# A change to a kernel

A Trainium2 kernel in raw Bass. Each change is traced through the code before it is run; then its result is given, and at the end why.

## The inputs

From the reference program:

~~~python
D_MODEL = 1024
BATCH = 1
SEQ = 256
DEPTH = 1
MLA_HEADS = 8
QK_NOPE = 64
QK_ROPE = 32
QK_HEAD = QK_NOPE + QK_ROPE
V_HEAD = 64
Q_LORA = 256
KV_LORA = 128
ROPE_THETA = 10000.0
Q_BLOCK = 128
CONV_GROUPS = 8
CONV_WIDTH = 512
CONV_K = 3
N_EXPERTS = 32
TOP_K = 4
D_FF = D_MODEL
SWIGLU_LIMIT = 7.0
SWIGLU_ALPHA = 1.702
EXPERT_BLOCK = 256
EPS = 1e-6
IN_SIZES = (Q_LORA, KV_LORA, QK_ROPE, CONV_WIDTH, CONV_WIDTH, CONV_WIDTH, D_MODEL, D_MODEL)
IN_COLS = sum(IN_SIZES)
IN_SPLITS = tuple(int(s) for s in np.cumsum(IN_SIZES)[:-1])
kernel_name = 'hybrid_mla_shortconv_moe_encoder'
_drawn_inputs = setup_inputs
def setup_inputs(seed: int = 0) -> dict:
    key = jax.random.key(seed)
    ks = jax.random.split(key, 24)
    L = DEPTH
    def nrm(k, shape, fan_in):
        return jax.random.normal(k, shape, jnp.float32) * fan_in ** -0.5
    def gain(k, n):
        return 1.0 + 0.02 * jax.random.normal(k, (L, n), jnp.float32)
    x = jax.random.normal(ks[0], (BATCH, SEQ, D_MODEL), jnp.float32)
    offs = jax.random.randint(ks[1], (BATCH, 1), 0, 1024, dtype=jnp.int32)
    positions = jnp.arange(SEQ, dtype=jnp.int32)[None, :] + offs
    return {
        'x': x,
        'positions': positions,
        'norm1_g': gain(ks[2], D_MODEL),
        'w_in': nrm(ks[3], (L, D_MODEL, IN_COLS), D_MODEL),
        'q_a_norm_g': gain(ks[4], Q_LORA),
        'kv_a_norm_g': gain(ks[5], KV_LORA),
        'w_uq': nrm(ks[6], (L, Q_LORA, MLA_HEADS * QK_HEAD), Q_LORA),
        'w_ukv': nrm(ks[7], (L, KV_LORA, MLA_HEADS * (QK_NOPE + V_HEAD)), KV_LORA),
        'q_norm_g': gain(ks[8], QK_HEAD),
        'k_norm_g': gain(ks[9], QK_HEAD),
        'conv_w': nrm(ks[10], (L, CONV_K, CONV_WIDTH), CONV_K),
        'w_o_mla': nrm(ks[11], (L, MLA_HEADS * V_HEAD, D_MODEL), MLA_HEADS * V_HEAD),
        'w_o_conv': nrm(ks[12], (L, CONV_WIDTH, D_MODEL), CONV_WIDTH),
        'w_o': nrm(ks[13], (L, D_MODEL, D_MODEL), D_MODEL),
        'norm2_g': gain(ks[14], D_MODEL),
        'router_w': nrm(ks[15], (L, D_MODEL, N_EXPERTS), D_MODEL),
        'router_b': 0.01 * jax.random.normal(ks[16], (L, N_EXPERTS), jnp.float32),
        'expert_w1': nrm(ks[17], (L, N_EXPERTS, D_MODEL, 2 * D_FF), D_MODEL),
        'expert_b1': 0.01 * jax.random.normal(ks[18], (L, N_EXPERTS, 2 * D_FF), jnp.float32),
        'expert_w2': nrm(ks[19], (L, N_EXPERTS, D_FF, D_MODEL), D_FF),
        'expert_b2': 0.01 * jax.random.normal(ks[20], (L, N_EXPERTS, D_MODEL), jnp.float32),
    }
def setup_inputs(seed=0):
    import zlib
    import numpy as np
    out = dict(_drawn_inputs(seed))
    spreads = {}
    factors = {'q_a_norm_g': 8.0,
     'kv_a_norm_g': 6.406,
     'q_norm_g': 8.0,
     'k_norm_g': 8.0,
     'expert_b1': 33.071,
     'expert_b2': 37.858,
     'norm2_g': 3.894,
     'router_b': 5.761}
    for name, (base, spread) in spreads.items():
        noise = np.random.default_rng([zlib.crc32(name.encode()), seed]).standard_normal(out[name].shape)
        drawn = base * np.exp(spread * noise) if base else spread * noise
        out[name] = __import__('jax').numpy.asarray(drawn.astype(out[name].dtype))
    for name, factor in factors.items():
        out[name] = (out[name] * factor).astype(out[name].dtype)
    return out
~~~

## The kernel

This version passes the check below. Parts that the changes do not touch are left out, as marked.

~~~python
import concourse.bass as bass
from concourse import mybir
from contextlib import ExitStack
import numpy as np
D, SEQ, P = 1024, 256, 128
TT, KT = SEQ // P, D // P
HEADS, NOPE, ROPE, VH = 8, 64, 32, 64
QK = NOPE + ROPE
HR = ROPE // 2
QL, KVL, CW = 256, 128, 512
A_COLS = QL + KVL + ROPE
CT = CW // P
# ... lines 13 to 18 stand in the diff
WARM = 10
EPS = 1e-6
THETA = 10000.0
LIMIT, ALPHA = 7.0, 1.702
def build(nc, x, positions, norm1_g, w_in, q_a_norm_g, kv_a_norm_g, w_uq, w_ukv, q_norm_g, k_norm_g,
          conv_w, w_o_mla, w_o_conv, w_o, norm2_g, router_w, router_b, expert_w1, expert_b1,
          expert_w2, expert_b2, out):
    fp32, i32, u32 = mybir.dt.float32, mybir.dt.int32, mybir.dt.uint32
    part32 = mybir.dt.float32r
    ALU, ACT, AX = mybir.AluOpType, mybir.ActivationFunctionType, mybir.AxisListType
    ds = bass.ds
    ctx = ExitStack()
    with ctx:
        def sb(name, cols, dt=fp32, rows=P):
            return ctx.enter_context(nc.sbuf_tensor(name, [rows, cols], dt))
        def sem(name):
            return ctx.enter_context(nc.semaphore(name))
        def view(region, at, *shape, rows=P):
            n = int(np.prod(shape))
            part = region[0:rows, at:at + n]
            if len(shape) == 1:
                return part
            names = "abc"[:len(shape)]
            text = f"p ({' '.join(names)}) -> p {' '.join(names)}"
            return part.rearrange(text, **{c: s for c, s in zip(names[1:], shape[1:])})
        def regions(stack, kind):
            return [stack.enter_context(nc.sbuf_tensor(name + kind, [P, cols], fp32)) for name, cols in (
                ("W1", KT * 2 * FF),
                ("W2", KT * D),
                ("W1B", KT * 2 * FF + SMALL),
# ... lines 49 to 53 left out
        W1_PARTS, W2_PARTS, W1B_PARTS, HT_PARTS, OT_PARTS, YB_PARTS = regions(ctx, "_parts")
        X = sb("X", TT * D)
        H = sb("H", TT * D)
        WA, ATT = W1B[:, 0:9984], W1B[:, 9984:9984 + 9024]
        SM = W1B[:, KT * 2 * FF:]
        w1_sb = view(W1, 0, KT, 2 * FF)
        w2_sb = view(W2, 0, KT, D)
        w_gates = [view(W1, i * 4096, KT, 2, 2 * P) for i in range(KT // 2)]
        w_o_sb = [view(W1, i * 4096, KT, 512) for i in range(2)]
        w_uc = w2_sb
        w_mla = view(W2, 0, CT, D)
        w_cnv = view(W2, CT * D, CT, D)
        w_branch = view(W2, 0, 2 * CT, D)
# ... lines 67 to 69 left out
        w_b = view(WA, 5888, KT, CW)
# ... lines 71 to 77 left out
        x_sb = view(X, 0, TT, D)
        h_sb = view(H, 0, TT, D)
        sq_a = [H[:, 1536:1536 + A_COLS], YB[:, 512:512 + A_COLS]]
        sq_q = [view(H, 768 * t, HEADS, QK) for t in range(TT)]
        sq_k = [view(YB, 512 * t, HEADS, NOPE) for t in range(TT)]
        prob = [view(H, 512 * i, TT, SEQ) for i in range(2)]
        prob_t = [view(H, 1024 + 512 * i, TT, SEQ) for i in range(2)]
        sig = [view(H, 512 * i, 2, SEQ) for i in range(2)]
        gated = [view(H, 1024 + 512 * i, 2, SEQ) for i in range(2)]
        hT = view(HT, 0, KT, SEQ)
        q_sb = view(ATT, 0, TT, HEADS, QK)
        kvx = view(ATT, 1536, TT, HEADS, KVX)
        qT = view(ATT, 4096, HEADS, SEQ)
        kT = view(ATT, 6144, HEADS, SEQ)
        lat = view(ATT, 8192, TT, QL + KVL)
        krg = view(ATT, 8960, TT, ROPE)
        latT = view(OT, 0, 3, SEQ)
# ... lines 95 to 100 stand in the diff
        gates_up = [view(W1B_PARTS, (4 + i) * 2 * FF, KT, 2, P) for i in range(2)]
        gates_low = [view(W1_PARTS, i * 4096, KT, 2, 2 * P) for i in range(KT // 2)]
        branch_up = [view(W1B_PARTS, 6 * 2 * FF + i * FF, 2 * CT, P) for i in range(2)]
        branch_low = view(W2_PARTS, 0, 2 * CT, D)
        mergedT = view(W1B, (KT - 1) * 2 * FF, KT, SEQ)
        w1b_sb = view(W1B, 0, KT, 2 * FF)
        w1_of = (w1b_sb, w1_sb)
        xT = view(HT, 0, KT, P)
        gate_sb, up_sb = HT[:, 1024:1536], HT[:, 1536:2048]
        sg_sb = YB[:, 0:512]
        comb = view(YB, 512, TT, P)
        pick_w = view(YB, 768, TT, P)
        y_sb = view(OT, 0, 2, 512)
        b1_sb = view(SM, 0, 2, 512, rows=2 * EXPERTS)
# ... lines 115 to 132 left out
        before = sb("before", P)
        ones = sb("ones", P)
        slots = sb("slots", CH)
        expert_no = sb("expert_no", TOPK * EXPERTS)
        qg_sb, kg_sb = sb("qg_sb", QK), sb("kg_sb", QK)
        rb_sb = sb("rb_sb", EXPERTS)
        par = ATT[0:32, 0:P]
        pos_i = ATT[0:TT, P:2 * P].bitcast(i32)
        pos_f = ATT[0:TT, 2 * P:3 * P]
        parT = sb("parT", 34)
        invf = sb("invf", HR)
        mhalf = sb("mhalf", 32)
        cos_sb, sin_sb = sb("cos_sb", TT * HR), sb("sin_sb", TT * HR)
        ss, ms, rs = sb("ss", 48), sb("ms", 48), sb("rs", 48)
        rq = sb("rq", 16)
        cmax = sb("cmax", 1)
        cmax_i = sb("cmax_i", 1, i32)
# ... lines 150 to 155 stand in the diff
        uq_in, ukv_in, b_in = sem("uq_in"), sem("ukv_in"), sem("b_in")
        uc_in = [sem(f"uc_in{i}") for i in range(2)]
        gates_in = [sem(f"gates_in{i}") for i in range(4)]
        mla_in, cnv_in = sem("mla_in"), sem("cnv_in")
        wo_in = [sem(f"wo_in{i}") for i in range(2)]
        router_in, b1_in, b2_in = sem("router_in"), sem("b1_in"), sem("b2_in")
        w1_in = [[sem(f"w1{'ab'[a]}_in{k}") for k in range(KT)] for a in range(2)]
        w2_in = [sem(f"w2_in{k}") for k in range(KT)]
        stored = [sem(f"stored{n}") for n in range(2 * TT)]
        consts, consts2 = sem("consts"), sem("consts2")
        pool_step, dve_step = sem("pool_step"), sem("dve_step")
        pos_ready, par_tr, x_sq, ms_ready, rs_ready = (sem(n) for n in ("pos_ready", "par_tr", "x_sq", "ms_ready", "rs_ready"))
        h_ready, h_tr, hT_ready = sem("h_ready"), sem("h_tr"), sem("hT_ready")
        lat_mm, lat_sq, lat_ready, lat_tr, latT_ready = (sem(n) for n in ("lat_mm", "lat_sq", "lat_ready", "lat_tr", "latT_ready"))
        q_mm, kv_mm, q_sq, k_sq, q_out, k_out, v_out = (sem(n) for n in ("q_mm", "kv_mm", "q_sq", "k_sq", "q_out", "k_out", "v_out"))
        rope_ready = sem("rope_ready")
        q_ready, k_ready, q_tr, k_tr, qT_ready, kT_ready = (sem(n) for n in ("q_ready", "k_ready", "q_tr", "k_tr", "qT_ready", "kT_ready"))
        uc_mm, b_mm, c_out, yT_ready = sem("uc_mm"), sem("b_mm"), sem("c_out"), sem("yT_ready")
        s_mm, max_ready, exp_ready, p_norm, p_tr, pT_ready, o_mm, oT_ready = (
# ... lines 175 to 180 stand in the diff
        x1_mm, x1_ready, x1_sq, h2_ready, x1_tr, x1T_ready = (
            sem(n) for n in ("x1_mm", "x1_ready", "x1_sq", "h2_ready", "x1_tr", "x1T_ready"))
        logit_mm, ntop_ready, ew_ready, mask_ready, rank_mm, count_ready = (
            sem(n) for n in ("logit_mm", "ntop_ready", "ew_ready", "mask_ready", "rank_mm", "count_ready"))
        pick0_ready = sem("pick0_ready")
        pick_ready, sel_ready, pickw_ready = sem("pick_ready"), sem("sel_ready"), sem("pickw_ready")
        gathered, xT_ready, w2_used = (sem(n) for n in ("gathered", "xT_ready", "w2_used"))
        w1_used = [sem("w1a_used"), sem("w1b_used")]
        gate_ready, up_ready, esig_ready, prod_ready, act_ready = (
            sem(n) for n in ("gate_ready", "up_ready", "esig_ready", "prod_ready", "act_ready"))
        pass_stored, rank_moved, pickw_tr, comb_ready, act_tr, actT_ready, y_low, y_high, comb_mm, added = (
            sem(n) for n in ("pass_stored", "rank_moved", "pickw_tr", "comb_ready", "act_tr", "actT_ready", "y_low", "y_high", "comb_mm", "added"))
        block = ctx.enter_context(nc.Block())
        def rows(w):
            return w.rearrange("(k p) n -> p k n", p=P)
        @block.sync
        def _(sp):
            for t in range(TT):
                sp.dma_start(x_sb[:, t, :], x[0, t * P:(t + 1) * P, :]).then_inc(x_in[t], 16)
            sp.dma_start(pos_i[:, :], positions[0].rearrange("(t p) -> t p", p=P)).then_inc(pos_in, 16)
            sp.dma_start(par[G1:G1 + 8, :], norm1_g[0].rearrange("(k p) -> k p", p=P)).then_inc(par_in, 16)
            sp.dma_start(par[G2:G2 + 8, :], norm2_g[0].rearrange("(k p) -> k p", p=P)).then_inc(par_in, 16)
            sp.dma_start(par[GL:GL + 2, :], q_a_norm_g[0].rearrange("(k p) -> k p", p=P)).then_inc(par_in, 16)
            sp.dma_start(par[GL + 2:GL + 3, :], kv_a_norm_g[0].rearrange("(k p) -> k p", p=P)).then_inc(par_in, 16)
            sp.dma_start(par[GC:GC + 12, :], conv_w[0].rearrange("w (k p) -> (w k) p", p=P)).then_inc(par_in, 16)
            wi = rows(w_in[0])
            for i in range(2):
                sp.dma_start(w_a[:, 4 * i:4 * i + 4, :], wi[:, 4 * i:4 * i + 4, 0:A_COLS]).then_inc(wa_in[i], 16)
            sp.dma_start(w_uq_sb, rows(w_uq[0])).then_inc(uq_in, 16)
            sp.dma_start(w_ukv_sb, w_ukv[0]).then_inc(ukv_in, 16)
            for i in range(2):
# ... lines 212 to 224 stand in the diff
                def load_w1(j, a, tiles=range(KT), free=False):
                    for k in tiles:
                        if not free:
                            sp.wait_ge(w1_used[a], (j + PAIRS * c) * KT + (k + 1))
                        sp.dma_start(w1_of[a][:, k, :], expert_w1[0, ds(j * 2 + a, 1), k * P:(k + 1) * P, :].rearrange("a p n -> p (a n)")).then_inc(w1_in[a][k], 16)
                def load_w2(j, a):
                    for k in range(KT):
                        sp.wait_ge(w2_used, (j + PAIRS * c) * (2 * KT) + (a * KT + k + 1))
                        sp.dma_start(w2_sb[:, k, :], expert_w2[0, ds(j * 2 + a, 1), k * P:(k + 1) * P, :].rearrange("a p n -> p (a n)")).then_inc(w2_in[k], 16)
                if isinstance(c, int):
                    load_w1(0, 0, range(3), free=True)
                    sp.wait_ge(gate_mm, KT // 2)
                    for i in range(2):
                        sp.dma_start(w_o_sb[i], rows(w_o[0])[:, :, 512 * i:512 * i + 512]).then_inc(wo_in[i], 16)
                    sp.wait_ge(gate_mm, 3 * KT // 4)
# ... lines 240 to 284 left out
            for n in range(2 * TT):
                sp.wait_ge(added, 4 * PAIRS + 1 + n)
                t, cols = n // 2, slice(512 * (n % 2), 512 * (n % 2) + 512)
                sp.dma_start(out[0, t * P:(t + 1) * P, cols], x_sb[:, t, cols]).then_inc(stored[n], 16)
# ... lines 289 to 291 left out
        def _(pool):
            n = [0]
            def link(ins):
                n[0] += 1
                ins.then_inc(pool_step, 1)
# ... lines 297 to 325 left out
            pool.wait_ge(o_mm, HEADS)
            link(pool.memset(rank[:, :, EXPERTS:], -1.0))
            for i in range(2):
                rows_i = slice(i * EXPERTS, (i + 1) * EXPERTS)
                link(pool.memset(half_mask[rows_i, i * CH:(i + 1) * CH], 1.0))
                link(pool.memset(half_mask[rows_i, (1 - i) * CH:(2 - i) * CH], 0.0))
            link(pool.memset(one_hot, 0.0))
            for i in range(2):
                part = one_hot[i * EXPERTS:(i + 1) * EXPERTS, :]
                link(pool.affine_select(out=part, in_=part, compare_op=ALU.not_equal, fill=1.0,
                                        base=0, pattern=[[-1, EXPERTS + 2]], channel_multiplier=1))
            pool.sem_inc(consts2, 1)
            for t in range(TT):
# ... lines 339 to 348 stand in the diff
                    last = act.activation(sq_a[t][:, a:b], bank[4 + 2 * t][:, a:b], ACT.Square, accum_out=ss[:, col:col + 1])
                last.then_inc(lat_sq, 1)
            for t in range(TT):
                act.wait_ge(q_mm, t + 1)
                for i in range(2):
                    last = act.activation(sq_q[t][:, 4 * i:4 * i + 4, :],
                                          bank[2 * t + i][:, 0:4 * QK].rearrange("p (h d) -> p h d", d=QK), ACT.Square)
                last.then_inc(q_sq, 1)
            for t in range(TT):
                act.wait_ge(kv_mm, t + 1)
                for i in range(2):
                    kv = bank[4 + 2 * t + i][:, :].rearrange("p (h d) -> p h d", d=NOPE + VH)
                    last = act.activation(sq_k[t][:, 4 * i:4 * i + 4, :], kv[:, :, 0:NOPE], ACT.Square)
                last.then_inc(k_sq, 1)
                for i in range(2):
                    kv = bank[4 + 2 * t + i][:, :].rearrange("p (h d) -> p h d", d=NOPE + VH)
                    last = act.activation(kvx[:, t, 4 * i:4 * i + 4, QK:KVX], kv[:, :, NOPE:], ACT.Copy)
                last.then_inc(v_out, 1)
            def conv_c(f):
                act.wait_ge(uc_mm, f + 1)
# ... lines 369 to 374 stand in the diff
                act.wait_ge(q_tr, i + 1)
                act.activation(qT[0:QK, 4 * g:4 * g + 4, t * P:(t + 1) * P],
                               bank[4 + i][0:QK, :].rearrange("p (h s) -> p h s", s=P), ACT.Copy).then_inc(qT_ready, 1)
            def head_exp(h):
                act.wait_ge(max_ready, h + 1)
                if h >= 2:
                    act.wait_ge(p_tr, h - 1)
                for t in range(TT):
                    c = TT * h + t
                    last = act.activation(prob[h % 2][:, t, :], bank[4 + h % 2][:, t * SEQ:(t + 1) * SEQ], ACT.Exp,
                                          bias=nm[:, c:c + 1], scale=rq[:, c:c + 1], accum_out=sums[:, c:c + 1])
                last.then_inc(exp_ready, 1)
# ... lines 387 to 395 stand in the diff
                act.activation(prob_t[h % 2], bank[6][:, :].rearrange("p (k s) -> p k s", s=SEQ), ACT.Copy).then_inc(pT_ready, 1)
                if h % 2 == 0 and h:
# ... lines 398 to 411 stand in the diff
                    act.wait_ge(cnv_in, 16)
                if d >= 4:
                    act.wait_ge(y_mm, d - 1)
                upper(branch_up[d % 2], w_branch[:, :, d * P:(d + 1) * P]).then_inc(branch_up_w, 1)
            def gate_sigmoid(d):
                act.wait_ge(gate_mm, d + 1)
                if d >= 2:
                    act.wait_ge(merged, d - 1)
                act.activation(sig[d % 2], bank[2 * (d % 2)][:, :].rearrange("p (g s) -> p g s", s=SEQ), ACT.Sigmoid).then_inc(sig_ready, 1)
            act.wait_ge(o_mm, HEADS)
            act.wait_ge(yT_ready, CT)
            gates_upper(2)
            upper(hT_parts[0], hT).then_inc(hT_up_ready, 1)
            gate_sigmoid(0)
            act.wait_ge(oT_ready, CT)
            upper(ocT_up[:, 0:CT, :], oT)
            upper(ocT_up[:, CT:, :], yT).then_inc(ocT_up_ready, 1)
            gates_upper(3)
            gate_sigmoid(1)
            branches_upper(2)
            for d in range(2, KT):
# ... lines 433 to 435 left out
                if d + 2 < KT:
                    gates_upper(d + 2)
            for i in range(2):
                for t in range(TT):
                    act.wait_ge(x1_ready, 2 * i + t + 1)
                    last = act.activation(h_sb[:, t, 512 * i:512 * i + 512], x_sb[:, t, 512 * i:512 * i + 512], ACT.Square, accum_out=ss[:, 40 + 2 * t + i:41 + 2 * t + i])
                    if i == 1:
                        last.then_inc(x1_sq, 1)
                        act.wait_ge(rs_ready, 6 + t)
                        act.activation(h_sb[:, t, :], x_sb[:, t, :], ACT.Copy, scale=rs[:, 40 + t:41 + t]).then_inc(h2_ready, 1)
# ... lines 446 to 451 left out
            def expert_out(e, a):
                act.wait_ge(act_tr, e + 1)
                act.activation(actT, ATP[:, :].rearrange("p (j s) -> p j s", s=P), ACT.Copy).then_inc(actT_ready, 1)
                act.wait_ge(w2_used, e * KT + 2 * KT)
                act.activation(y_sb[a * CH:(a + 1) * CH, 1, :], YP[CH:P, :], ACT.Copy).then_inc(y_high, 1)
            def two_experts(j, c, last):
# ... lines 458 to 463 left out
                act.activation(comb, CTP[:, 0:SEQ].rearrange("p (t s) -> p t s", s=P), ACT.Copy).then_inc(comb_ready, 1)
# ... lines 465 to 478 left out
        def _(pe):
# ... lines 480 to 495 left out
            for t in range(TT):
                pe.wait_ge(hT_ready, 2 * t + 2)
                for k in range(KT):
                    pe.wait_ge(wa_in[k // 4], 16)
                    last = pe.matmul(bank[4 + 2 * t][:, 0:A_COLS], hT[:, k, t * P:(t + 1) * P], w_a[:, k, :], start=(k == 0), stop=(k == KT - 1))
                last.then_inc(lat_mm, 1)
            for t in range(TT):
                pe.wait_ge(lat_ready, t + 1)
                for k in range(3):
                    last = pe.transpose(bank[5 + 2 * t][:, k * P:(k + 1) * P], lat[:, t, k * P:(k + 1) * P], ident[:, :])
                last.then_inc(lat_tr, 1)
                pe.wait_ge(latT_ready, t + 1)
                pe.wait_ge(uq_in, 16)
                for i in range(2):
                    for k in range(2):
                        last = pe.matmul(bank[2 * t + i][:, 0:4 * QK], latT[:, k, t * P:(t + 1) * P],
                                         w_uq_sb[:, k, i * 4 * QK:(i + 1) * 4 * QK], start=(k == 0), stop=(k == 1))
                last.then_inc(q_mm, 1)
                pe.wait_ge(ukv_in, 16)
# ... lines 515 to 520 stand in the diff
                if part == 0:
                    if f < 2:
                        pe.wait_ge(q_out, f + 1)
                        pe.wait_ge(q_sq, f + 1)
# ... lines 525 to 538 stand in the diff
                    last.then_inc(b_mm, 1)
            def head_scores(h):
                if h >= 2:
                    pe.wait_ge(exp_ready, h - 1)
                for t in range(TT):
                    last = pe.matmul(bank[4 + h % 2][:, t * SEQ:(t + 1) * SEQ], qT[0:QK, h, t * P:(t + 1) * P], kT[0:QK, h, :], start=True, stop=True)
                last.then_inc(s_mm, 1)
            def head_out(h):
                pe.wait_ge(pT_ready, h + 1)
                if h >= 2 and h % 2 == 0:
                    pe.wait_ge(oT_ready, h // 2)
# ... lines 550 to 576 stand in the diff
            pe.wait_ge(q_ready, 1)
            pe.wait_ge(k_out, 2)
            pe.wait_ge(v_out, 2)
            for i in range(4):
                t, g = i // 2, i % 2
                for h in range(4):
                    last = pe.transpose(bank[4 + i][0:QK, h * P:(h + 1) * P], q_sb[:, t, 4 * g + h, :], ident[:, :])
                last.then_inc(q_tr, 1)
            conv_group(4)
            pe.wait_ge(k_ready, 1)
            for i in range(4):
                t, g = i // 2, i % 2
                pe.wait_ge(qT_ready, i + 1)
                for h in range(4):
# ... lines 591 to 612 left out
            def branches(d):
                if d >= 2:
                    pe.wait_ge(merged, d - 1)
                pe.wait_ge(oT_ready, CT)
                pe.wait_ge(yT_ready, CT)
# ... lines 618 to 622 left out
                for g, v in enumerate((oT, yT)):
                    dst = bank[2 * (d % 2) + 1][:, g * SEQ:(g + 1) * SEQ]
                    for k in range(CT):
                        n, cols = g * CT + k, slice(d * P, (d + 1) * P)
                        if d < 2:
                            last = pe.matmul(dst, w_branch[:, n, cols], v[:, k, :], start=(k == 0), stop=(k == CT - 1))
                        else:
                            last = in_parts(dst, (branch_up[d % 2][:, n, :], branch_low[:, n, cols]), (ocT_up[:, n, :], ocT_low[g][:, k, :]), k == 0, k == CT - 1)
# ... lines 631 to 661 left out
            def logits(t):
                for k in range(KT):
# ... lines 664 to 668 left out
                    last = pe.matmul(bank[4 + 2 * t][:, 0:EXPERTS], hT[:, k, t * P:(t + 1) * P], rw_sb[:, k, :], start=(k == 0), stop=(k == KT - 1))
# ... lines 670 to 684 left out
            def gather_tile(t, done=None):
                for k in range(KT):
                    dst = (XTP0, XTP1)[k // 4][:, (k % 4) * P:(k % 4 + 1) * P]
                    last = pe.matmul(dst, h_sb[:, t, k * P:(k + 1) * P], pick[:, t, :], start=(t == 0 and k % 4 == 0), stop=True, skip_group_check=True)
                    if done is not None and k % 4 == 3:
                        last.then_inc(done, 1)
            def gather(count):
                pe.wait_ge(pick_ready, count)
                for k in range(KT):
                    dst = (XTP0, XTP1)[k // 4][:, (k % 4) * P:(k % 4 + 1) * P]
                    for t in range(TT):
                        last = pe.matmul(dst, h_sb[:, t, k * P:(k + 1) * P], pick[:, t, :], start=(t == 0), stop=(t == TT - 1))
# ... lines 697 to 707 left out
            def gate_up(pair, a, biased=False):
# ... lines 709 to 713 left out
                for k in range(KT):
# ... lines 715 to 717 left out
                    for s, dst in enumerate((GATE, UP)):
                        for g in range(2):
                            at = s * FF + g * 512
                            last = pe.matmul(dst[g * CH:(g + 1) * CH, :], xT[:, k, a * CH:(a + 1) * CH], w1_of[a][:, k, at:at + 512], start=False, stop=True, skip_group_check=True)
                    last.then_inc(w1_used[a], 1)
            def expert_y(pair, a):
# ... lines 724 to 733 left out
                for k in range(KT):
                    pe.wait_ge(w2_in[k], e * 16 + 16)
                    g, q = divmod(k, 4)
# ... lines 737 to 739 left out
            def two_experts(j, c, last):
# ... lines 741 to 751 left out
                for t in range(TT):
                    ins = pe.transpose(CTP[:, t * P:(t + 1) * P], pick_w[:, t, :], ident[:, :])
                ins.then_inc(pickw_tr, 1)
# ... lines 755 to 758 left out
                for t, dsts in enumerate(((CMB, CTP), (ATP, YP))):
# ... lines 760 to 784 left out
        def _(dve):
            n_step = [0]
            def link(ins):
                n_step[0] += 1
                ins.then_inc(dve_step, 1)
# ... lines 790 to 792 left out
            mult, add, sub = ALU.mult, ALU.add, ALU.subtract
# ... lines 794 to 799 left out
            for t in range(TT):
                dve.wait_ge(x_sq, t + 1)
                scaled(t, 1, D)
            dve.wait_ge(par_tr, 1)
            dve.tensor_copy(parT[:, 0:31], bank[7][:, 0:31])
            link(dve.tensor_copy(parT[:, 32:34], bank[7][:, 32:34]))
            for t in range(TT):
                dve.wait_ge(rs_ready, t + 1)
                dve.tensor_scalar(h_sb[:, t, :], x_sb[:, t, :], rs[:, t:t + 1], None, mult).then_inc(h_ready, 1)
            def norm_out(t, i, g, done):
                dve.tensor_tensor(hT[:, 4 * i:4 * i + 4, t * P:(t + 1) * P], bank[2 * t + i][:, :].rearrange("p (k s) -> p k s", s=P),
                                  bc(parT[:, g + 4 * i:g + 4 * i + 4].unsqueeze(2), P, 4, P), mult).then_inc(done, 1)
            for t in range(TT):
# ... lines 813 to 818 stand in the diff
                last = dve.tensor_scalar(ang[:, t, :], invf[:, :], parT[:, 32 + t:33 + t], None, mult)
            link(last)
            two_pi = 2 * np.pi
            c1 = 6.28125
            c2 = float(np.round((two_pi - c1) * 2 ** 17) / 2 ** 17)
            c3 = two_pi - c1 - c2
            magic = 1.5 * 2 ** 23
            link(dve.tensor_scalar(kk, ang, 1 / two_pi, magic, mult, add))
            link(dve.tensor_scalar(kk, kk, -magic, None, add))
            link(dve.scalar_tensor_tensor(r, kk, -c1, ang, mult, add))
            link(dve.scalar_tensor_tensor(r, kk, -c2, r, mult, add))
            link(dve.scalar_tensor_tensor(r, kk, -c3, r, mult, add))
            link(dve.tensor_scalar(r, r, 0.5, None, mult))
            link(dve.tensor_tensor(z, r, r, mult))
            s_c, c_c, f = [], [], 1.0
            for i in range(1, 14):
                f *= i
                (s_c if i % 2 else c_c).append((-1) ** (i // 2) / f)
            s_c = s_c[1:]
            dve.tensor_scalar(sp_, z, s_c[-1], None, mult)
            link(dve.tensor_scalar(cp_, z, c_c[-1], None, mult))
            for i in range(len(s_c) - 2, -1, -1):
                dve.scalar_tensor_tensor(sp_, sp_, s_c[i], z, add, mult)
                link(dve.scalar_tensor_tensor(cp_, cp_, c_c[i], z, add, mult))
            dve.scalar_tensor_tensor(sn_, sp_, 1.0, r, add, mult)
            link(dve.tensor_scalar(cs_, cp_, 1.0, None, add))
            cos_t, sin_t = (v[:, :].rearrange("p (t r) -> p t r", t=TT) for v in (cos_sb, sin_sb))
# ... lines 846 to 851 stand in the diff
                dve.wait_ge(lat_sq, t + 1)
                scaled(2 + 2 * t, 1, QL, last=False)
                scaled(3 + 2 * t, 1, KVL)
                dve.tensor_tensor(krg[:, t, :], raw[:, QL + KVL:A_COLS], kg_sb[:, NOPE:QK], mult)
                dve.wait_ge(rs_ready, 3 + t)
                dve.tensor_scalar(lat[:, t, 0:QL], raw[:, 0:QL], rs[:, 2 + 2 * t:3 + 2 * t], None, mult)
                dve.tensor_scalar(lat[:, t, QL:], raw[:, QL:QL + KVL], rs[:, 3 + 2 * t:4 + 2 * t], None, mult).then_inc(lat_ready, 1)
                dve.wait_ge(lat_tr, t + 1)
                dve.tensor_tensor(latT[:, :, t * P:(t + 1) * P], bank[5 + 2 * t][:, 0:3 * P].rearrange("p (k s) -> p k s", s=P),
                                  bc(parT[:, GL:GL + 3].unsqueeze(2), P, 3, P), mult).then_inc(latT_ready, 1)
            def rotate(src, tmp, dst, cos, sin, shape):
                t1, t2 = src(0), src(1)
                dve.tensor_tensor(tmp[0], t1, cos, mult)
# ... lines 865 to 867 left out
                dve.tensor_tensor(dst(0), tmp[0], tmp[1], sub)
                return dve.tensor_tensor(dst(1), tmp[2], tmp[3], add)
# ... lines 870 to 908 left out
            def conv(f):
                u, b = bank[2 * (f % 2)][:, 0:SEQ], bank[2 * (f % 2) + 1][:, 0:SEQ]
                c, y = cu[f % 2], y_tmp[f % 2]
                w = [parT[:, GC + CT * i + f:GC + CT * i + f + 1] for i in range(3)]
# ... lines 913 to 918 left out
                link(dve.scalar_tensor_tensor(y, c[:, 1:SEQ + 1], w[1], y, mult, add))
                link(dve.scalar_tensor_tensor(y, c[:, 2:SEQ + 2], w[2], y, mult, add))
                dve.wait_ge(b_mm, f + 1)
                dve.tensor_tensor(yT[:, f, :], b, y, mult).then_inc(yT_ready, 1)
            def head_max(h):
                dve.wait_ge(s_mm, h + 1)
                pair = slice(TT * h, TT * h + TT)
                link(dve.tensor_reduce(mx[:, pair], bank[4 + h % 2][:, :].rearrange("p (t s) -> p t s", t=TT), AX.X, ALU.max))
                dve.scalar_tensor_tensor(nm[:, pair], mx[:, pair], -1.0, rq[:, pair], mult, mult).then_inc(max_ready, 1)
            def head_norm(h):
                dve.wait_ge(exp_ready, h + 1)
                pair = slice(TT * h, TT * h + TT)
                link(dve.reciprocal(rsum[:, pair], sums[:, pair]))
# ... lines 932 to 956 stand in the diff
            def merge(d):
                dve.wait_ge(sig_ready, d + 1)
                dve.wait_ge(y_mm, d + 1)
                g = gated[d % 2]
# ... lines 961 to 967 stand in the diff
            gates_lower(3)
            branches_lower(2)
            merge(1)
            dve.wait_ge(ocT_up_ready, 1)
            lower(ocT_low[0], oT, ocT_up[:, 0:CT, :])
            lower(ocT_low[1], yT, ocT_up[:, CT:, :]).then_inc(ocT_low_ready, 1)
            for d in range(2, KT):
                if d + 2 < KT:
                    gates_lower(d + 2)
                if d + 1 < KT:
                    branches_lower(d + 1)
                merge(d)
            def x1_add(t, i):
                dve.wait_ge(x1_mm, 2 * i + t + 1)
                cols = slice(512 * i, 512 * i + 512)
                dve.tensor_tensor(x_sb[:, t, cols], bank[4 + 2 * t + i][:, :], x_sb[:, t, cols], add).then_inc(x1_ready, 1)
# ... lines 984 to 986 left out
            def x1_norm(t):
                dve.wait_ge(x1_sq, t + 1)
                link(dve.tensor_tensor(ss[:, 40 + 2 * t:41 + 2 * t], ss[:, 40 + 2 * t:41 + 2 * t], ss[:, 41 + 2 * t:42 + 2 * t], add))
                dve.tensor_scalar(ms[:, 40 + t:41 + t], ss[:, 40 + 2 * t:41 + 2 * t], 1.0 / D, EPS, mult, add).then_inc(ms_ready, 1)
            def route(t):
                eight = slice(8 * t, 8 * t + 8)
# ... lines 993 to 1008 left out
            def build_pick(cols, tiles=range(TT), done=pick_ready):
                for t in tiles:
                    for a in range(2):
                        last = dve.tensor_scalar(pick[:, t, a * CH:(a + 1) * CH], slots[:, :], rank[:, t, cols[a]], None, ALU.is_equal)
# ... lines 1013 to 1026 left out
            build_pick([slice(0, 1), slice(1, 2)], [0], pick0_ready)
# ... lines 1028 to 1031 left out
            def gather_out(count):
                for i, src in enumerate((XTP0, XTP1)):
                    dve.wait_ge(gathered, count * 2 + (i - 1))
                    dve.tensor_tensor(xT[:, 4 * i:4 * i + 4, :], src[:, :].rearrange("p (k s) -> p k s", s=P),
                                      bc(parT[:, G2 + 4 * i:G2 + 4 * i + 4].unsqueeze(2), P, 4, P), mult).then_inc(xT_ready, 1)
            def swiglu(pair, a, first=False):
# ... lines 1038 to 1040 left out
                if not first:
# ... lines 1042 to 1055 left out
            def two_experts(j, c, last):
# ... lines 1057 to 1059 left out
                for t in range(TT):
                    for a in range(2):
                        ins = dve.tensor_scalar(pick_w[:, t, a * CH:(a + 1) * CH], slots[:, :], rank[:, t, ds(j * 2 + a, 1)], wd[:, t, ds(j * 2 + a, 1)], ALU.is_equal, mult)
                ins.then_inc(pickw_ready, 1)
# ... lines 1064 to 1070 left out
                for t, dsts in enumerate(((CMB, CTP), (ATP, YP))):
                    for i in range(2):
                        dve.wait_ge(comb_mm, pair * 4 + (2 * t + i + 1))
                        cols = slice(512 * i, 512 * i + 512)
                        dve.tensor_tensor(x_sb[:, t, cols], dsts[i][:, :], x_sb[:, t, cols], add).then_inc(added, 1)
            def experts(c):
# ... lines 1077 to 1079 left out
                if isinstance(c, int):
                    build_pick([slice(0, 1), slice(1, 2)], [1])
                else:
                    build_pick([slice(0, 1), slice(1, 2)])
# ... lines 1084 to 1098 left out
                swiglu(c * PAIRS, 0, first=isinstance(c, int))
# ... lines 1100 to 1112 left out
def kernel(**inputs):
# ... lines 1114 to 1123 left out
    args.append(nc.dram_tensor("out_x", (1, SEQ, D), _mybir.dt.float32, kind="ExternalOutput").ap())
# ... lines 1125 to 1127 left out
~~~

## The check

Each version is built for the chip and then run in the instruction-level simulator with its race detector on. The run must end, and the outputs must be finite and agree with the reference within bounds. A version can fail by a data race, a semaphore race, a deadlock, NaN or inf, wrong values, a read of memory that it has not written, or a refusal by the build. The simulator fills memory that was never written with NaN and refuses most reads of bytes that still belong to an earlier tile.

## Change 1, to the kernel above

~~~diff
--- before.py
+++ after.py
@@ -13,6 +13,7 @@
 EXPERTS, TOPK, FF = 32, 4, 1024
 CH = 64
 PASSES = SEQ // CH
+WHOLE = 4
 PAIRS = EXPERTS // 2
 KVX = NOPE + ROPE + VH
 SMALL = 2793
@@ -95,6 +96,10 @@
         oT = view(OT, 0, CT, SEQ)
         yT = view(YB, 0, CT, SEQ)
         rope_t = [view(YB, 32 * i, TT, HR) for i in range(8)]
+        w_uc_low, w_b_low = view(W2_PARTS, 0, KT, D), view(W1B_PARTS, 5888, KT, CW)
+        hT_early = [view(W1_PARTS, 8192 + i * KT * SEQ, KT, SEQ) for i in range(2)]
+        conv_up = [view(W1_PARTS, 12288 + i * D, KT, P) for i in range(3)]
+        gates_up_early = [view(W1_PARTS, 12288 + i * 2 * FF, KT, 2, P) for i in range(2)]
         hT_parts = (view(W1B_PARTS, 3 * 2 * FF, KT, SEQ), view(HT_PARTS, 0, KT, SEQ))
         ocT_up = view(W1B_PARTS, KT * 2 * FF, 2 * CT, SEQ)
         ocT_low = (view(OT_PARTS, 0, CT, SEQ), view(YB_PARTS, 0, CT, SEQ))
@@ -150,6 +155,8 @@
         G1, G2, GL, GC = 0, 8, 16, 19
         bank = [ctx.enter_context(nc.psum_tensor(f"bank{i}", [P, 512], fp32)) for i in range(8)]
         GATE, UP, XTP0, XTP1, CTP, ATP, YP, CMB = bank
+        def gates_up_of(d):
+            return (gates_up_early if d < 2 else gates_up)[d % 2]
         x_in = [sem(f"x_in{t}") for t in range(TT)]
         par_in, pos_in, gains_in, rb_in = sem("par_in"), sem("pos_in"), sem("gains_in"), sem("rb_in")
         wa_in = [sem(f"wa_in{i}") for i in range(2)]
@@ -175,6 +182,7 @@
             sem(n) for n in ("s_mm", "max_ready", "exp_ready", "p_norm", "p_tr", "pT_ready", "o_mm", "oT_ready"))
         hT_up_ready, hT_low_ready, ocT_up_ready, ocT_low_ready = (
             sem(n) for n in ("hT_up_ready", "hT_low_ready", "ocT_up_ready", "ocT_low_ready"))
+        conv_up_w, conv_low_w = sem("conv_up_w"), sem("conv_low_w")
         gate_up_w, gate_low_w, branch_up_w, branch_low_w = (
             sem(n) for n in ("gate_up_w", "gate_low_w", "branch_up_w", "branch_low_w"))
         gate_mm, y_mm, sig_ready, merged = sem("gate_mm"), sem("y_mm"), sem("sig_ready"), sem("merged")
@@ -212,13 +220,18 @@
                 sp.dma_start(w_uc[:, 4 * i:4 * i + 4, :],
                              wi[:, 4 * i:4 * i + 4, A_COLS:A_COLS + 2 * CW]).then_inc(uc_in[i], 16)
             sp.dma_start(w_b, wi[:, :, A_COLS + 2 * CW:A_COLS + 3 * CW]).then_inc(b_in, 16)
-            for i in range(KT // 2):
+            def load_gates(i):
                 for g in range(2):
                     at = A_COLS + 3 * CW + g * D + i * 2 * P
                     sp.dma_start(w_gates[i][:, :, g, :], wi[:, :, at:at + 2 * P]).then_inc(gates_in[i], 16)
+            load_gates(0)
+            load_gates(1)
             sp.wait_ge(uc_mm, CT)
             sp.dma_start(w_mla, rows(w_o_mla[0])).then_inc(mla_in, 16)
             sp.dma_start(w_cnv, rows(w_o_conv[0])).then_inc(cnv_in, 16)
+            sp.wait_ge(gate_mm, 2)
+            load_gates(2)
+            load_gates(3)
             sp.wait_ge(yT_ready, CT)
             sp.wait_ge(o_mm, HEADS)
             def load_experts(c):
@@ -339,10 +352,30 @@
                 power(40 + t, 1, 6 + t)
         @block.scalar
         def _(act):
+            def upper(dst, src):
+                return act.activation(dst.bitcast(part32), src, ACT.Copy)
+            def conv_upper(i):
+                f, part = divmod(i, 3)
+                act.wait_ge(b_in if part == 2 else uc_in[1], 16)
+                if i < WHOLE + 3:
+                    act.wait_ge(uc_in[0], 16)
+                else:
+                    act.wait_ge(b_mm if part == 2 else uc_mm, f)
+                w = w_b[:, :, f * P:(f + 1) * P] if part == 2 else w_uc[:, :, part * CW + f * P:part * CW + (f + 1) * P]
+                upper(conv_up[i % 3], w).then_inc(conv_up_w, 1)
+            def gates_upper(d):
+                act.wait_ge(gates_in[d // 2], 32)
+                if d < 2:
+                    act.wait_ge(b_mm, CT)
+                if d >= 4:
+                    act.wait_ge(gate_mm, d - 1)
+                upper(gates_up_of(d), w_gates[d // 2][:, :, :, (d % 2) * P:(d % 2 + 1) * P]).then_inc(gate_up_w, 1)
             for t in range(TT):
                 act.wait_ge(x_in[t], 16)
                 act.activation(HT[:, t * D:(t + 1) * D], x_sb[:, t, :], ACT.Square,
                                accum_out=ss[:, t:t + 1]).then_inc(x_sq, 1)
+            act.wait_ge(hT_ready, 2 * TT)
+            upper(hT_early[0], hT).then_inc(hT_up_ready, 1)
             for t in range(TT):
                 act.wait_ge(lat_mm, t + 1)
                 for a, b, col in ((0, QL, 2 + 2 * t), (QL, QL + KVL, 3 + 2 * t), (QL + KVL, A_COLS, 6 + t)):
@@ -369,6 +402,8 @@
                 if f >= 2:
                     act.wait_ge(yT_ready, f - 1)
                 act.activation(c_sb[f % 2], bank[2 * (f % 2)][:, SEQ:2 * SEQ], ACT.Copy).then_inc(c_out, 1)
+            conv_upper(4)
+            conv_upper(5)
             conv_c(0)
             for i in range(4):
                 t, g = i // 2, i % 2
@@ -387,9 +422,12 @@
             def head_pair_out(i):
                 act.wait_ge(o_mm, 2 * i + 2)
                 act.activation(oT[:, i, :], bank[7][:, 0:SEQ], ACT.Copy).then_inc(oT_ready, 1)
+            conv_upper(6)
             head_exp(0)
             conv_c(1)
             for h in range(HEADS):
+                if 7 + h < 3 * CT:
+                    conv_upper(7 + h)
                 if h + 1 < HEADS:
                     head_exp(h + 1)
                 act.wait_ge(p_tr, h + 1)
@@ -398,14 +436,9 @@
                     head_pair_out(h // 2 - 1)
                 if h in (3, 6):
                     conv_c(2 if h == 3 else 3)
+                if h in (5, 6):
+                    gates_upper(h - 5)
             head_pair_out(HEADS // 2 - 1)
-            def upper(dst, src):
-                return act.activation(dst.bitcast(part32), src, ACT.Copy)
-            def gates_upper(d):
-                act.wait_ge(gates_in[d // 2], 32)
-                if d >= 4:
-                    act.wait_ge(gate_mm, d - 1)
-                upper(gates_up[d % 2], w_gates[d // 2][:, :, :, (d % 2) * P:(d % 2 + 1) * P]).then_inc(gate_up_w, 1)
             def branches_upper(d):
                 if d == 2:
                     act.wait_ge(mla_in, 16)
@@ -515,6 +548,10 @@
                 for i in range(2):
                     last = pe.matmul(bank[4 + 2 * t + i][:, :], latT[:, 2, t * P:(t + 1) * P], w_ukv_sb[:, 512 * i:512 * i + 512], start=True, stop=True)
                 last.then_inc(kv_mm, 1)
+            def in_parts(dst, w, v, first, last):
+                for n, (i, j) in enumerate(((0, 1), (1, 0), (0, 0))):
+                    ins = pe.matmul(dst, w[i].bitcast(part32), v[j].bitcast(part32), start=(first and n == 0), stop=(last and n == 2))
+                return ins
             def conv_group(i):
                 f, part = divmod(i, 3)
                 pair = 2 * (f % 2)
@@ -525,14 +562,21 @@
                     else:
                         pe.wait_ge(yT_ready, f - 1)
                 dst = bank[pair + part // 2][:, (part % 2) * SEQ:(part % 2 + 1) * SEQ]
+                if i >= WHOLE:
+                    pe.wait_ge(conv_low_w, i - WHOLE + 1)
+                    pe.wait_ge(hT_low_ready, 1)
                 for k in range(KT):
                     if part == 2:
-                        pe.wait_ge(b_in, 16)
-                        w = w_b[:, k, f * P:(f + 1) * P]
+                        cols = slice(f * P, (f + 1) * P)
+                        whole, low = w_b[:, k, cols], w_b_low[:, k, cols]
                     else:
-                        pe.wait_ge(uc_in[k // 4], 16)
-                        w = w_uc[:, k, part * CW + f * P:part * CW + (f + 1) * P]
-                    last = pe.matmul(dst, w, hT[:, k, :], start=(k == 0), stop=(k == KT - 1))
+                        cols = slice(part * CW + f * P, part * CW + (f + 1) * P)
+                        whole, low = w_uc[:, k, cols], w_uc_low[:, k, cols]
+                    if i >= WHOLE:
+                        last = in_parts(dst, (conv_up[i % 3][:, k, :], low), [v[:, k, :] for v in hT_early], k == 0, k == KT - 1)
+                    else:
+                        pe.wait_ge(b_in if part == 2 else uc_in[k // 4], 16)
+                        last = pe.matmul(dst, whole, hT[:, k, :], start=(k == 0), stop=(k == KT - 1))
                 if part == 1:
                     last.then_inc(uc_mm, 1)
                 elif part == 2:
@@ -550,27 +594,20 @@
                 for k in range(TT):
                     last = pe.matmul(bank[7][VH * (h % 2):VH * (h % 2) + VH, 0:SEQ], kvx[:, k, h, QK:KVX], prob_t[h % 2][:, k, :], start=(k == 0), stop=(k == TT - 1))
                 last.then_inc(o_mm, 1)
-            def in_parts(dst, w, v, first, last):
-                for n, (i, j) in enumerate(((0, 1), (1, 0), (0, 0))):
-                    ins = pe.matmul(dst, w[i].bitcast(part32), v[j].bitcast(part32), start=(first and n == 0), stop=(last and n == 2))
-                return ins
             def gates(d):
                 if d < 2:
                     pe.wait_ge(yT_ready, d + 3)
                 else:
                     pe.wait_ge(sig_ready, d - 1)
                 pe.wait_ge(gates_in[d // 2], 32)
+                pe.wait_ge(gate_low_w, d + 1)
                 if d >= 2:
-                    pe.wait_ge(gate_low_w, d - 1)
-                    pe.wait_ge(hT_low_ready, 1)
+                    pe.wait_ge(hT_low_ready, 2)
                 for g in range(2):
                     dst = bank[2 * (d % 2)][:, g * SEQ:(g + 1) * SEQ]
                     for k in range(KT):
                         cols = slice((d % 2) * P, (d % 2 + 1) * P)
-                        if d < 2:
-                            last = pe.matmul(dst, w_gates[d // 2][:, k, g, cols], hT[:, k, :], start=(k == 0), stop=(k == KT - 1))
-                        else:
-                            last = in_parts(dst, (gates_up[d % 2][:, k, g, :], gates_low[d // 2][:, k, g, cols]), [v[:, k, :] for v in hT_parts], k == 0, k == KT - 1)
+                        last = in_parts(dst, (gates_up_of(d)[:, k, g, :], gates_low[d // 2][:, k, g, cols]), [v[:, k, :] for v in (hT_early if d < 2 else hT_parts)], k == 0, k == KT - 1)
                 last.then_inc(gate_mm, 1)
             for i in range(4):
                 conv_group(i)
@@ -813,6 +850,19 @@
                 for i in range(2):
                     dve.wait_ge(h_tr, 2 * t + i + 1)
                     norm_out(t, i, G1, hT_ready)
+            def lower(low, whole, up):
+                return dve.tensor_tensor(low.bitcast(part32), whole, up, sub)
+            def gates_lower(d):
+                dve.wait_ge(gate_up_w, d + 1)
+                lower(*(w[d // 2][:, :, :, (d % 2) * P:(d % 2 + 1) * P] for w in (gates_low, w_gates)), gates_up_of(d)).then_inc(gate_low_w, 1)
+            def conv_lower(i):
+                f, part = divmod(i, 3)
+                dve.wait_ge(conv_up_w, i - WHOLE + 1)
+                if part == 2:
+                    pair = [w[:, :, f * P:(f + 1) * P] for w in (w_b_low, w_b)]
+                else:
+                    pair = [w[:, :, part * CW + f * P:part * CW + (f + 1) * P] for w in (w_uc_low, w_uc)]
+                lower(*pair, conv_up[i % 3]).then_inc(conv_low_w, 1)
             dve.wait_ge(consts, 2)
             ang, kk, r, z, sp_, cp_, sn_, cs_ = rope_t
             for t in range(TT):
@@ -846,6 +896,8 @@
             dve.scalar_tensor_tensor(sin_t, sn_, 2.0, cs_, mult, mult)
             link(dve.scalar_tensor_tensor(cos_t, sn_, -2.0, sn_, mult, mult))
             link(dve.tensor_scalar(cos_t, cos_t, 1.0, None, add))
+            dve.wait_ge(hT_up_ready, 1)
+            lower(hT_early[1], hT, hT_early[0]).then_inc(hT_low_ready, 1)
             dve.wait_ge(gains_in, 32)
             for t in range(TT):
                 raw = bank[4 + 2 * t]
@@ -932,25 +984,28 @@
                 for t in range(TT):
                     last = dve.tensor_scalar(prob[h % 2][:, t, :], prob[h % 2][:, t, :], rsum[:, TT * h + t:TT * h + t + 1], None, mult)
                 last.then_inc(p_norm, 1)
+            conv_lower(4)
+            conv_lower(5)
             conv(0)
             for i in range(4):
                 t, g = i // 2, i % 2
                 dve.wait_ge(k_tr, i + 1)
                 dve.tensor_copy(kT[0:QK, 4 * g:4 * g + 4, t * P:(t + 1) * P], bank[4 + i][0:QK, :].rearrange("p (h s) -> p h s", s=P)).then_inc(kT_ready, 1)
+            conv_lower(6)
             head_max(0)
             head_norm(0)
             conv(1)
             for h in range(HEADS):
                 if h + 1 < HEADS:
                     head_max(h + 1)
+                    if 7 + h < 3 * CT:
+                        conv_lower(7 + h)
                     head_norm(h + 1)
+                if h == 6:
+                    gates_lower(0)
                 if h in (3, 6):
                     conv(2 if h == 3 else 3)
-            def lower(low, whole, up):
-                return dve.tensor_tensor(low.bitcast(part32), whole, up, sub)
-            def gates_lower(d):
-                dve.wait_ge(gate_up_w, d - 1)
-                lower(*(w[d // 2][:, :, :, (d % 2) * P:(d % 2 + 1) * P] for w in (gates_low, w_gates)), gates_up[d % 2]).then_inc(gate_low_w, 1)
+            gates_lower(1)
             def branches_lower(d):
                 dve.wait_ge(branch_up_w, d - 1)
                 lower(*(w[:, :, d * P:(d + 1) * P] for w in (branch_low, w_branch)), branch_up[d % 2]).then_inc(branch_low_w, 1)
@@ -961,7 +1016,7 @@
                 link(dve.tensor_tensor(g, sig[d % 2], bank[2 * (d % 2) + 1][:, :].rearrange("p (g s) -> p g s", s=SEQ), mult))
                 dve.tensor_tensor(mergedT[:, d, :], g[:, 0, :], g[:, 1, :], add).then_inc(merged, 1)
             gates_lower(2)
-            dve.wait_ge(hT_up_ready, 1)
+            dve.wait_ge(hT_up_ready, 2)
             dve.wait_ge(gate_mm, 2)
             lower(hT_parts[1], hT, hT_parts[0]).then_inc(hT_low_ready, 1)
             merge(0)
~~~

### Trace

1. The hunks in order.
 - Constants: `WHOLE = 4`.
 - Views: `w_uc_low` (W2_PARTS 0..8192), `w_b_low` (W1B_PARTS 5888..9984), `hT_early` (W1_PARTS 8192..10240 and 10240..12288), `conv_up` (12288, 13312, 14336, 1024 columns each), `gates_up_early` (12288..14336 and 14336..16384).
 - `gates_up_of`: the early pair for d<2. New semaphores `conv_up_w`, `conv_low_w`.
 - SP: gate loads 0 and 1 stay early; loads 2 and 3 move behind `gate_mm` 2.
 - ACT: `upper` and `gates_upper` are hoisted and `conv_upper` is new; there is an early split of hT; `conv_upper(4..6)` stand before the head loop, and `conv_upper(7..11)` and `gates_upper(0)`, `(1)` are spread over the heads.
 - PE: `in_parts` is hoisted; conv groups 4..11 and gates 0 and 1 use parts; `hT_low_ready` becomes 2 for later gates.
 - DVE: `lower` and `gates_lower` are hoisted and `conv_lower` is new; the early hT low part and new calls are added; `hT_up_ready` becomes 2.

2. Does W1 hold two things at once? `w_gates[0]` and `[1]` fill 0..8192. `hT_early`, `conv_up` and `gates_up_early` all lie in 8192..16384, exactly the space of `w_gates[2]` and `[3]`. Those loads now follow `sp.wait_ge(gate_mm, 2)`. PE reads `hT_early` and `gates_up_early` last in gates(1), and the Trainium skill's tensor engine page says matmuls complete in program order, so `gate_mm` 2 covers conv reads too. DVE's reads precede `gate_low_w` 2, which gates(1) waits on. The old code loaded all of W1 at this point without a wait, so no older user owned it. Closed.

3. The hT split. `norm_out` increments `hT_ready` twice per t, 4 in all; ACT waits `2 * TT` = 4, then writes `hT_early[0]` and raises `hT_up_ready` to 1. DVE waits for 1, then writes `hT_early[1]` and raises `hT_low_ready` to 1. DVE's read of hT, which it wrote itself, is ordered through ACT's wait. hT stays intact for the latent matmuls and conv groups 0..3. The late in-place split waits `hT_up_ready` 2 and `gate_mm` 2; its own increment makes `hT_low_ready` 2, which gates(2) waits for. Gates 0 and 1 do not need that second value, so no cycle forms.

4. Rotation of `conv_up[i % 3]`. Groups 4, 5, 6 use slots 1, 2, 0 for the first time.
 - i=7: f=2, part 1, waits `uc_mm` 2, raised by group 4. Slot 1 is free.
 - i=8: waits `b_mm` 2, raised by group 5. Slot 2 is free.
 - i=9: waits `uc_mm` 3, raised by group 7, which follows group 6. Slot 0 is free.
 - i=10: `uc_mm` 3 is group 7, the slot's previous user.
 - i=11: `b_mm` 3 is group 8, the slot's previous user.
 DVE's reads of a slot precede `conv_low_w`, on which the matmul depends. Closed.

5. Is the DMA wait sufficient once groups >= 4 lose `uc_in` and `b_in` on PE? `conv_upper(4)` and `(6)` wait `uc_in[1]` and `uc_in[0]`; `conv_upper(5)` waits `b_in`. Later ACT entries follow these. DVE waits `conv_up_w`, i-3 for group i: 1 for group 4, 8 for group 11. PE waits `conv_low_w`, likewise 1 and 8. Calls on both engines run 4, 5, 6, then 7+h for h=0..4, so each count names the right group.

6. In-place lows. `conv_lower` writes the same columns as it reads, with identical patterns. Each group owns its own 128 columns: part 0 at f*128, part 1 at 512+f*128, and w_b at f*128. Groups 0..3 read u columns 0..256, c columns 0..128 and b columns 0..128. Group 4 alters c columns 128..256, group 5 b columns 128..256, group 6 u columns 256..384; none is still wanted whole. The alias of W2 and W2_PARTS stands in omitted lines, but the in-place use of `branch_low` over `w_branch` rests on it.

7. Overwrites of the lows. `w_mla` and `w_cnv` replace W2 after `uc_mm` CT, which group 10 raises; `w_uc_low` is no longer read. The b lows at W1B 5888..9984 meet `load_w1(0, 0, range(3))` (0..6144), `hT_parts[0]` (6144..8192) and `gates_up` (from 8192). All come after `yT_ready` CT and `o_mm` HEADS. `yT_ready` 4 needs `b_mm` 4. Closed.

8. Early gates. `gates_upper(0)` needs `gates_in[0]` 32 and `b_mm` 4, so `conv_up` is dead. Its slots, 0 and 1, do not overlap each other. DVE waits `gate_up_w` d+1 and PE `gate_low_w` d+1; the sequence 1, 2, 3... holds into d=2 and beyond. d=2 and 3 first write `gates_up` in W1B only after the `o_mm` and `yT_ready` waits; d=4 waits `gate_mm` 3, so gates(2) has read that slot. `gates_in[d // 2]` for d=4 is index 2, loaded after `gate_mm` 2. No cycle, since gates 0 and 1 need only index 0.

9. Could ACT and PE block each other? The PE head loop is left out (591..612), so the placement of groups 5..11 is not printed. The constraints are these:
 - ACT `conv_upper(7)` at h=0 needs group 4, printed before the heads.
 - ACT h=1 needs group 5. DVE `conv(1)` before its loop already needs `b_mm` 2, so group 5 must come that early in the old code.
 - ACT h=2 and 3 need group 7, ACT h=4 group 8. DVE `conv(2)` at h=3 already demanded group 8 before `head_max(5)`.
 - ACT h=5 demands group 11 after `pT_ready` 6. DVE `conv(3)` demanded it at h=6. Even a group 11 placed in PE's h=6 before its transposes would need only ACT work through h=5, already issued.
 - The lows run ahead: `conv_lower(6)` precedes head 0, `conv_lower(7+h)` sits in head h after `head_max(h+1)`.
 A placement of one group per head, 6+h, fits every one.

10. DVE and gates 0 and 1. `gates_lower(0)` stands after `head_norm(7)` and before `conv(3)`; its ACT half was issued at h=5. `gates_lower(1)` follows the loop, and its ACT half is at h=6, after `conv_c(3)`. `conv_c(3)` waits `uc_mm` 4 and `yT_ready` 2, neither behind these. PE gates(0) already needed `yT_ready` 3, and gates(1) 4, which DVE produces at h=6. For gates(1) the new wait falls close to the old one. A gates(0) issued before head_scores(7) would block; that line is not printed.

11. Numbers and legality. `in_parts` computes up*low + low*up + up*up and drops low*low, as gates 2..7 already do. `start` is set on k=0, n=0 only, and groups sharing a bank run one after another, so the bits cleared by `first_mm`, described on the Trainium skill's PSUM page, belong to a finished sum. Writers use `bitcast(part32)` for every part. VectorE's lower has two SBUF inputs, both from partition 0, so the quadrant warning does not apply. No SBUF tensor is added, only two semaphores.

12. Names: `upper`, `lower`, `in_parts`, `gates_up_of` are all defined before first call, and `sub` is bound ahead of `lower`.

13. Weighing. No printed race or miscount was found. The riskiest new access is the reuse of W1 12288..16384 by conv parts, early gate parts and then gate loads; it closes with `act.wait_ge(b_mm, CT)` and `sp.wait_ge(gate_mm, 2)`. The residual risk is a hang in the omitted PE loop. The forecast is a pass.

Verdict before the run: it passes the check (chance of passing: 87 in 100).

### Result

The version passed the check.

## Why change 1 passed

A near version deadlocked:

~~~text
DeadlockException: Deadlock detected!
simulate(): machine quiescent with 27 timeline(s) still parked — deadlock:
  core 0 I-1290: parked on SemWait { wait: SyncWait { sync_type: semaphore, id: 193, ant_name: Some("o_mm"), wait_mode: sem_ge_imm, wait_value: Some(8), wait_reg: None }, receive_overhead_ns: 35 }
  core 0 I-1364: parked on SemWait { wait: SyncWait { sync_type: semaphore, id: 188, ant_name: Some("max_ready"), wait_mode: sem_ge_imm, wait_value: Some(1), wait_reg: None }, receive_overhead_ns: 8 }
[cut]
~~~

From that version to this one:

~~~diff
--- before.py
+++ after.py
@@ -423,6 +423,6 @@
                 act.wait_ge(o_mm, 2 * i + 2)
                 act.activation(oT[:, i, :], bank[7][:, 0:SEQ], ACT.Copy).then_inc(oT_ready, 1)
+            conv_upper(6)
             head_exp(0)
-            conv_upper(6)
             conv_c(1)
             for h in range(HEADS):
~~~

The weakest point is the order of two calls on ScalarE. The version prints `conv_upper(6)` and then `head_exp(0)`. On VectorE, `conv_lower(6)` stands before `head_max(0)` and waits `dve.wait_ge(conv_up_w, i - WHOLE + 1)`, which is 3. Calls 4, 5 and 6 of `conv_upper` raise that count to 3, and call 6 comes before `head_exp(0)`. VectorE can therefore go on to `head_max(0)`, which raises `max_ready` to 1 for `act.wait_ge(max_ready, h + 1)`.

The near version has the two ScalarE lines swapped, and that closes a cycle. `head_exp(0)` waits for `max_ready` 1, whose increment lies behind `conv_lower(6)`. That call waits for the third `conv_up_w`, whose increment lies behind `head_exp(0)`. Instruction I-1364, parked on `max_ready` with value 1, is very likely this `head_exp(0)`. I-1290, parked on `o_mm` with value 8, is likely a later user stopped as a consequence; the message does not name its engine. The cut message does not show the VectorE wait.

The deciding rule comes from the code: each engine's waits block its own later instructions, and two engines must not each stand at a wait whose increment lies behind the wait at which the other stands.

On a chip. No chip run of this version is shown, and a pass in the simulator leaves that open.

The trace in hindsight. The forecast was right. Step 9 came nearest. It says of the low parts that "`conv_lower(6)` precedes head 0", but never sets this against the place of `conv_upper(6)` before `head_exp(0)`, the order whose reverse the near run shows to be fatal. Step 4's slot rotation and step 5's counts (1 for group 4, 8 for group 11) agree with the code on a recount. Steps 9 and 10 rested on the left-out head loop of TensorE, and step 6 on the left-out aliasing of `W2` and `W2_PARTS`; the pass settles these doubts for the simulator only.

To carry over. When paired work is woven into two engines' queues, as the upper and low parts are here, check for each pair that the producer's call stands before any wait on its own queue that the consumer's engine satisfies only after the paired call.
